# A change to a kernel

A Trainium2 kernel in Tile for eight cores. Each change is traced through the code before it is run; then its result is given, and at the end why.

## The inputs

From the reference program:

~~~python
D_MODEL = 1024
BATCH = 1
SEQ = 256
DEPTH = 2
HEAD_DIM = 64
N_GROUPS = 4
GROUP_WIDTH = D_MODEL // N_GROUPS
GROUP_HEADS = GROUP_WIDTH // HEAD_DIM
MIX_WIDTH = N_GROUPS * GROUP_WIDTH
IN_COLS = 9 * GROUP_WIDTH
MOBA_BLOCK = 256
MOBA_TOPK = 3
MOBA_QCHUNK = 16
DILATED_CFGS = ((128, 1), (512, 4), (2048, 16))
BAND = 128
CONV_WIDTH = 31
FFN_CONV_WIDTH = 3
D_FF = 2816
N_MEM = 256
ROPE_THETA = 10000.0
EPS = 1e-6
ATTN_SCALE = HEAD_DIM ** -0.5
kernel_name = 'hybrid_moba_dilated_conformer_block'
_drawn_inputs = setup_float32
def setup_float32(seed: int = 0) -> dict:
    key = jax.random.key(0)
    ks = jax.random.split(key, 24)
    f32 = jnp.float32
    def nrm(k, shape, scale):
        return jax.random.normal(k, shape, f32) * scale
    def gain(k, shape):
        return 1.0 + 0.02 * jax.random.normal(k, shape, f32)
    return {
        'x': nrm(ks[0], (BATCH, SEQ, D_MODEL), 1.0),
        'mem': nrm(ks[1], (BATCH, N_MEM, D_MODEL), 1.0),
        'norm_mix': gain(ks[2], (DEPTH, D_MODEL)),
        'w_in': nrm(ks[3], (DEPTH, D_MODEL, IN_COLS), D_MODEL ** -0.5),
        'q_norm_a': gain(ks[4], (DEPTH, HEAD_DIM)),
        'k_norm_a': gain(ks[5], (DEPTH, HEAD_DIM)),
        'q_norm_b': gain(ks[6], (DEPTH, HEAD_DIM)),
        'k_norm_b': gain(ks[7], (DEPTH, HEAD_DIM)),
        'q_norm_m': gain(ks[8], (DEPTH, HEAD_DIM)),
        'k_norm_m': gain(ks[9], (DEPTH, HEAD_DIM)),
        'mem_norm': gain(ks[10], (DEPTH, D_MODEL)),
        'w_mem_kv': nrm(ks[11], (DEPTH, D_MODEL, 2 * GROUP_WIDTH), D_MODEL ** -0.5),
        'conv_w': nrm(ks[12], (DEPTH, CONV_WIDTH, GROUP_WIDTH), CONV_WIDTH ** -0.5),
        'conv_b': nrm(ks[13], (DEPTH, GROUP_WIDTH), 0.02),
        'conv_ln_g': gain(ks[14], (DEPTH, GROUP_WIDTH)),
        'conv_ln_b': nrm(ks[15], (DEPTH, GROUP_WIDTH), 0.02),
        'w_conv_out': nrm(ks[16], (DEPTH, GROUP_WIDTH, GROUP_WIDTH), GROUP_WIDTH ** -0.5),
        'out_norm': gain(ks[17], (DEPTH, MIX_WIDTH)),
        'w_out': nrm(ks[18], (DEPTH, MIX_WIDTH, D_MODEL), MIX_WIDTH ** -0.5),
        'norm_ffn': gain(ks[19], (DEPTH, D_MODEL)),
        'w_up': nrm(ks[20], (DEPTH, D_MODEL, 2 * D_FF), D_MODEL ** -0.5),
        'ffn_conv_w': nrm(ks[21], (DEPTH, FFN_CONV_WIDTH, 2 * D_FF), FFN_CONV_WIDTH ** -0.5),
        'ffn_conv_b': nrm(ks[22], (DEPTH, 2 * D_FF), 0.02),
        'w_down': nrm(ks[23], (DEPTH, D_FF, D_MODEL), D_FF ** -0.5),
    }
def setup_float32(seed=0):
    import zlib
    import numpy as np
    out = dict(_drawn_inputs(seed))
    spreads = {}
    factors = {'q_norm_a': 7.508,
     'k_norm_a': 6.61,
     'q_norm_b': 7.186,
     'k_norm_b': 6.813,
     'q_norm_m': 5.41,
     'k_norm_m': 5.119,
     'mem_norm': 3.676,
     'conv_ln_g': 4.91,
     'conv_ln_b': 5.162,
     'out_norm': 2.747,
     'norm_ffn': 3.852,
     'ffn_conv_b': 3.697}
    for name, (base, spread) in spreads.items():
        noise = np.random.default_rng([zlib.crc32(name.encode()), seed]).standard_normal(out[name].shape)
        drawn = base * np.exp(spread * noise) if base else spread * noise
        out[name] = __import__('jax').numpy.asarray(drawn.astype(out[name].dtype))
    for name, factor in factors.items():
        out[name] = (out[name] * factor).astype(out[name].dtype)
    return out
def setup_inputs():
    return {k: jnp.asarray(v).astype(jnp.bfloat16) for k, v in setup_float32(0).items()}
~~~

## The kernel

This version passes the check below. Parts that the changes do not touch are left out, as marked.

~~~python
import numpy as np
import ml_dtypes
from concourse import mybir
import concourse.bass as bass
AF = mybir.ActivationFunctionType
ALU = mybir.AluOpType
AX = mybir.AxisListType
ET = mybir.EngineType
f32 = mybir.dt.float32
f16 = mybir.dt.float16
bf = mybir.dt.bfloat16
GROUPS = [list(range(8))]
EPS = 1e-6
# ... lines 14 to 20 left out
def _tables():
# ... lines 22 to 31 left out
    bias = []
# ... lines 33 to 41 left out
    return np.ascontiguousarray(cs), np.stack(bias), pick.astype(ml_dtypes.bfloat16)
def kernel(tc, ins, outs):
    nc = tc.nc
    V, S, P, T, D = nc.vector, nc.scalar, nc.gpsimd, nc.tensor, nc.sync
    cs_np, bias_np, pick_np = _tables()
    cs_d = nc.inline_tensor(cs_np, name="rope_cs")
# ... lines 48 to 53 stand in the diff
    def dma(out, in_, eng=None):
        i = (eng or D).dma_start(out=out, in_=in_)
        for g in gate[0] or ():
            tc.add_manual_dep(i.ins, g.ins.name, mybir.DependencyInfo(mybir.DependencyClass.Sync, mybir.DependencyReason.DATA), reason="order")
        return i
    pid = nc.partition_id()
    selfcol = pid * 64 + (pid // 4) * 512
    memcol = (pid % 4) * 64
    with tc.sbuf_pool(name="sb", bufs=1) as sb, tc.psum_pool(name="pp", bufs=1) as pp, \
            tc.manual_schedule(engines={ET.PE, ET.DVE, ET.Activation}):
        cnt = [0]
        def ps(bank, shape, dt=f32):
            cnt[0] += 1
            n = int(np.prod(shape[1:]))
            t = pp.tile([128, 512 if dt == f32 else 1024], dt, name=f"bank{bank}_{cnt[0]}", tag=f"bank{bank}")
            v = t[0 : shape[0], 0:n]
            if len(shape) == 3:
                v = v.rearrange("p (a b) -> p a b", a=shape[1])
            elif len(shape) == 4:
                v = v.rearrange("p (a b c) -> p a b c", a=shape[1], b=shape[2])
            return v
        def st(shape, dt, name):
            cnt[0] += 1
            return sb.tile(shape, dt, name=f"{name}_{cnt[0]}")
        def sc(shape, dt, name, bufs=1):
            cnt[0] += 1
            return sb.tile(shape, dt, name=f"{name}_{cnt[0]}", tag=name, bufs=bufs)
# ... lines 81 to 87 left out
        def bc_mid(ap, k):
            return ap.unsqueeze(1).to_broadcast([ap.shape[0], k, ap.shape[1]])
        def bc_in(ap, n):
            return ap.unsqueeze(2).to_broadcast([ap.shape[0], ap.shape[1], n])
        act = S.activation
        xm = st([64, 1024], bf, "xm")
        xs = st([128, 2, 1024], bf, "xs")
        idb = st([128, 128], bf, "idb")
        hcon = st([128, 3, 128], f16, "hcon")
        idh, cen0, cen1 = hcon[:, 0, :], hcon[:, 1, :], hcon[:, 2, :]
        cvm = st([16, 2, 128], bf, "cvm")
        cv = st([86, 2, 128], bf, "cv")
        gr = st([6, 2, 64], bf, "gr")
# ... lines 101 to 106 stand in the diff
        wcv = [st([128, 8, 512], bf, f"wcv{l}") for l in range(2)]
        wco = [st([128, 2, 256], bf, f"wco{l}") for l in range(2)]
        wo = [st([128, 8, 1024], bf, f"wo{l}") for l in range(2)]
        woc = [st([128, 2, 1024], bf, f"woc{l}") for l in range(2)]
        wup = [st([128, 8, 704], bf, f"wup{l}") for l in range(2)]
        wdn = [st([128, 3, 1024], bf, f"wdn{l}") for l in range(2)]
        def load_self(l, js=range(4)):
            for j in js:
                src = (selfcol, selfcol + 256, memcol + 2048, selfcol + 512)[j]
                dma(w4[l][:, :, 64 * j : 64 * j + 64],
                    ins["w_in"][l][:, bass.ds(src, 64)].rearrange("(k p) c -> p k c", p=128))
        def load_kv(l, js=range(2)):
            for j in js:
                dma(wkv[l][:, :, 64 * j : 64 * j + 64],
                    ins["w_mem_kv"][l][:, bass.ds(memcol + 256 * j, 64)].rearrange("(k p) c -> p k c", p=128))
# ... lines 122 to 128 left out
        def load_out_conv(l):
            dma(woc[l][:], ins["w_out"][l][512:768, :].rearrange("(k p) c -> p k c", p=128))
        def load_out(l, part):
            w = ins["w_out"][l]
            if part < 2:
                dma(wo[l][0:64, 4 * part : 4 * part + 4, :], w[256 * part : 256 * part + 256, :].rearrange("(k p) c -> p k c", p=64))
            else:
                dma(wo[l][64:128, 0:4, :], w[768:1024, :].rearrange("(k p) c -> p k c", p=64))
        def load_up(l, j):
            dma(wup[l][:, :, 352 * j : 352 * j + 352],
                ins["w_up"][l][:, bass.ds(pid * 352 + 2816 * j, 352)].rearrange("(k p) c -> p k c", p=128))
# ... lines 140 to 152 stand in the diff
            lambda: dma(pick[:], pick_d[bass.ds(pid // 4, 1)].rearrange("o a b c -> (o a) b c")),
            lambda: dma(csT[:], cs_d[:]),
            lambda: dma(hcon[:], idh_d[:].rearrange("p (a b) -> p a b", a=3)),
            lambda: dma(cv[18:20, :, :], ins["conv_b"].rearrange("l (r p) -> r l p", p=128)),
            lambda: dma(cv[24:86, :, :], ins["conv_w"].rearrange("l j (t p) -> (j t) l p", p=128)),
            lambda: dma(cv[20:22, :, :], ins["conv_ln_g"].rearrange("l (r p) -> r l p", p=128)),
            lambda: dma(cv[22:24, :, :], ins["conv_ln_b"].rearrange("l (r p) -> r l p", p=128)),
            lambda: dma(cv[16:18, :, :], on[:, 512:768].rearrange("l (r p) -> r l p", p=128)),
            lambda: dma(cv[0:8, :, :], ins["norm_ffn"].rearrange("l (r p) -> r l p", p=128)),
# ... lines 162 to 167 stand in the diff
            for f in small[:n]:
# ... lines 169 to 187 stand in the diff
        eps1, eps256 = eps[:, 0:1], eps[:, 1:2]
        ones = st([128, 128], bf, "ones")
        P.memset(ones[:], 2.0 ** -10)
        ones18 = st([128, 128], bf, "ones18")
        P.memset(ones18[:], 2.0 ** -18)
        onesf = st([128, 128], f32, "onesf")
        P.memset(onesf[:], 1.0)
        on256 = st([128, 128], bf, "on256")
        P.memset(on256[:], 2.0 ** -8)
        d1 = st([128, 128], bf, "d1")
        P.memset(d1[:], 0.0)
        P.memset(d1[0:64, 0:64], 2.0 ** -8)
        P.memset(d1[64:128, 64:128], 2.0 ** -8)
# ... lines 201 to 209 stand in the diff
        snd = st([128, 8, 32], f16, "snd")
        P.memset(snd[64:128, :, :], 0.0)
        def hview(key, i):
            t = hts[key][i]
            return t[:, :, 32:288] if key == "m" else t[:]
        def hk(key, k):
            return hview(key, k // 4)[:, k % 4, :]
        def warm(bank, n):
            p = ps(bank, [128, 4, 128])
            for _ in range(n):
                T.matmul(p, ones[:], bc_mid(ones[:], 4), start=True, stop=True)
# ... lines 221 to 226 stand in the diff
        gmix = st([128, 2, 8], f32, "gmix")
        V.tensor_scalar(gmix[:], gp0[:, :, 0:8], 1.0 / 16, None, ALU.mult)
        gmem = st([128, 2, 8], f32, "gmem")
        V.tensor_copy(gmem[:], gp0[:, :, 8:16])
        ssx = st([128, 2], f32, "ssx")
        junk = sc([128, 8, 4, 32], bf, "part0")
        junk = junk[:].rearrange("p a b c -> p (a b c)")
        xmT_p = ps(6, [128, 8, 64], bf)
        xps = [ps(h, [128, 4, 256], bf) for h in range(2)]
        mhT = st([128, 8, 256], f16, "mhT")
        xT = st([128, 8, 32], f32, "xT")
        idf = st([128, 128], f32, "idf")
        mh = [st([128, 8, 32], f16, f"mh{l}") for l in range(2)]
        def gather_mem(l):
            with tc.collective(replica_groups=GROUPS, shared_outs=[mhT[:]], sems=1) as cc:
                inc = cc.remote_dma_broadcast_einops(
# ... lines 243 to 268 stand in the diff
            for k in range(8):
                T.transpose(xmT_p[:, k, 0:32], xm[0:32, 128 * k : 128 * k + 128], idb[0:32, 0:32])
            V.tensor_copy(xT[:], xmT_p[:, :, 0:32])
            V.tensor_tensor(mh[1][:], mr[:], bc_in(gmem[:, 1, :], 32), ALU.mult)
        def start_ms():
            V.tensor_scalar(mcol0[:, 1, :], ssx[:], 2.0 ** -18, None, ALU.mult)
            rstd(mcol0[:, 0, :], mcol0[:, 1, :], eps256)
        def start_msb():
            V.tensor_copy(idf[:], idb[:])
            p = ps(6, [128, 256])
            for t in range(2):
# ... lines 280 to 286 stand in the diff
        cvT = st([128, 2, 86], f32, "cvT")
        fT = st([128, 2, 3, 8], f32, "fT")
        def start_tabs():
            G = ps(5, [128, 4, 2, 64])
            for j in range(4):
                T.matmul(G[:, j, :, :], pick[:, j, :], gr[:], start=True, stop=True)
            S.copy(Gs[:], G)
            def tabs(l, G):
                sw = bass.AP(G.tensor, G.offset + 64 * l + 32, [list(G.ap[0]), [128, 2], [-32, 2], [1, 32]])
                for t in range(2):
                    V.tensor_tensor(tabA[l][:, t, 0:2, :], G[:, 0:2, l, :], bc_mid(csT[:, t, 0, :], 2), ALU.mult)
# ... lines 298 to 303 left out
        def start_cv():
# ... lines 305 to 308 left out
            V.tensor_scalar(cvT[:, :, 0:8], p[:, :, 0:8], 1.0 / 16, None, ALU.mult)
        def start_fr():
            p2 = ps(7, [128, 2, 3, 8], bf)
            for l in range(2):
                for t in range(3):
                    w = min(128, 352 - 128 * t)
                    T.transpose(p2[0:w, l, t, :], fr[:, l, 128 * t : 128 * t + w], idb[0:8, 0:8])
            V.tensor_copy(fT[:, :, 0:2, :], p2[:, :, 0:2, :])
            V.tensor_copy(fT[0:96, :, 2, :], p2[0:96, :, 2, :])
        C_FFN, C_ON, C_ONC, C_CB, C_LG, C_LB, C_CW = 0, 8, 16, 18, 20, 22, 24
        kmT = [st([64, 256], f16, f"kmT{l}") for l in range(2)]
# ... lines 320 to 328 stand in the diff
                kv = o["kv"]
                kf = o["kf"] = sc([128, 2, 128], f16, "kf")
                S.copy(kf[:], kv)
                sq = sc([128, 2, 64], f32, "ksq")
                V.tensor_tensor(sq[:], kf[:, :, 0:64], kf[:, :, 0:64], ALU.mult)
                o["ss"] = sc([128, 2], f32, "kss")
                V.tensor_reduce(o["ss"][:], sq[:], AX.X, ALU.add)
                rstd(o["ss"][:], o["ss"][:], eps1, 1.0 / 64)
                vmm[l] = kf[:, :, 64:128]
            def norm():
                kn = sc([128, 2, 64], f16, "kn")
                for t in range(2):
                    V.scalar_tensor_tensor(kn[:, t, :], o["kf"][:, t, 0:64], o["ss"][:, t : t + 1], Gs[:, 3, l, :], ALU.mult, ALU.mult)
                kp = ps(b1, [64, 256], f16)
                for t in range(2):
                    T.transpose(kp[:, 128 * t : 128 * t + 128], kn[:, t, :], idh)
                S.copy(kmT[l][:], kp)
            return proj, stats, norm
        def mix(l, x, extra=()):
# ... lines 348 to 350 left out
            def a_proj0():
                o["pq"] = [ps(2 + t, [128, 256]) for t in range(2)]
                for k in range(4):
                    for t in range(2):
                        T.matmul(o["pq"][t], hk("m", k)[:, 128 * t : 128 * t + 128], w4[l][:, k, :], start=(k == 0), stop=False)
            def a_proj1():
                for t in range(2):
                    for k in range(4, 8):
                        T.matmul(o["pq"][t], hk("m", k)[:, 128 * t : 128 * t + 128], w4[l][:, k, :], start=False, stop=(k == 7))
            def a_ms():
                o["e"] = sc([128, 2], f32, "ae")
                if l == 0:
# ... lines 363 to 376 stand in the diff
                sq = o["sq", t] = sc([128, 3, 64], f32, f"asq{t}")
                act(sq[:], qf[:, 0:3, :], AF.Square)
            def a_rope(t):
                qf = o["qf", t]
                t1 = o["t1", t] = sc([128, 3, 64], f16, f"t1{t}")
                V.tensor_tensor(t1[:], qf[:, 0:3, :], tabA[l][:, t, :, :], ALU.mult)
                t2 = o["t2", t] = sc([128, 2, 64], f16, f"t2{t}")
                pa = qf[:, 0:2, :]
                swapped = bass.AP(pa.tensor, pa.offset + 32, [list(pa.ap[0]), [64, 2], [-32, 2], [1, 32]])
# ... lines 386 to 392 left out
            def a_qn(t):
                qn = o["qn", t] = sc([128, 3, 64], f16, f"qn{t}")
                V.tensor_tensor(qn[:], o["t1", t][:], bc_in(o["ss", t][:], 64), ALU.mult)
                o["tp", t] = ps(t, [64, 2, 128], f16)
                for j in range(2):
                    T.transpose(o["tp", t][:, j, :], qn[:, j, :], idh)
                if t == 0:
                    o["tm"] = ps(7, [64, 2, 128], f16)
                T.transpose(o["tm"][:, t, :], qn[:, 2, :], idh)
            def a_v():
# ... lines 403 to 405 left out
            def a_qkT(t):
                if t == 0:
                    o["qT"] = sc([64, 2, 128], f16, "qT")
                    o["kT"] = sc([64, 2, 128], f16, "kT")
                if t == 0:
                    S.copy(o["qT"][:, t, :], o["tp", t][:, 0, :])
                    S.copy(o["kT"][:, t, :], o["tp", t][:, 1, :])
                else:
                    V.tensor_copy(o["qT"][:, t, :], o["tp", t][:, 0, :])
                    V.tensor_copy(o["kT"][:, t, :], o["tp", t][:, 1, :])
# ... lines 416 to 430 stand in the diff
            RNG = ((0, 128), (128, 384), (384, 640))
            def a_max(i):
                a, b = RNG[i]
                lp = o["lp", i]
                if i < 2:
                    V.tensor_tensor_reduce(out=o["lg"][:, a:b], in0=lp, in1=bias[:, a:b], scale=-1.0, scalar=1e38,
                                           op0=ALU.add, op1=ALU.min, accum_out=o["nm"][:, i : i + 1])
                    e = act(o["pr"][:, a:b], o["lg"][:, a:b], AF.Exp, bias=o["nm"][:, i : i + 1], scale=-1.0, accum_out=o["sm"][:, i : i + 1])
                    gate[0] = [e]
                else:
                    V.tensor_reduce(o["nm"][:, 2:3], lp, AX.X, ALU.max, negate=True)
                    act(o["pr"][:, a:b], lp, AF.Exp, bias=o["nm"][:, 2:3], accum_out=o["sm"][:, 2:3])
# ... lines 443 to 445 left out
                V.tensor_scalar(o["pr"][:, a:b], o["pr"][:, a:b], o["ars"][:, i : i + 1], None, ALU.mult)
# ... lines 447 to 453 left out
                    V.tensor_copy(o["pT"][:, a:b, :], o["pt", i])
                else:
                    S.copy(o["pT"][:, a:b, :], o["pt", i])
            def a_pv(i):
                v, pT = o["v"], o["pT"]
# ... lines 459 to 470 left out
            def a_send():
                rcv = o["rcv"] = sc([128, 8, 32], f16, "rcv")
                with tc.collective(replica_groups=GROUPS, shared_outs=[rcv[:]], sems=1) as cc:
                    inc = cc.remote_dma_broadcast_einops(rcv[:], snd[:], remote_sem=cc.sems[0], rearrange="R p S f -> S p R f")
                    cc.wait_inc(cc.sems[0], inc, acquire=[rcv[:]])
            def c_win(i):
                if i == 0:
                    o["win"] = sc([128, 8, 64], f16, "win")
                V.tensor_copy(o["win"][:, 4 * i : 4 * i + 4, :], hts["m"][i][:, :, bass.ds(pid * 32, 64)])
            def c_proj(i):
                if i == 0:
                    o["cp"] = ps(4, [128, 4, 64])
                    o["cmm"] = bank_group()
                for k in range(4 * i, 4 * i + 4):
                    for c in range(4):
# ... lines 486 to 492 stand in the diff
            def c_val():
                v = o["cv"] = sc([128, 2, 64], f32, "cval")
                V.tensor_tensor(v[:], o["cp"][:, 0:2, :], bc_mid(o["rw"][:], 2), ALU.mult)
            def sigmoid(g):
# ... lines 497 to 504 stand in the diff
                V.tensor_tensor(u[:], o["cv"][:], o["g"][:], ALU.mult)
                o["prod"] = sc([128, 62, 32], f16, "prod")
            def c_prod(n):
                j0, j1, eng = TAPS[n]
                ua = o["u"][:]
                cw = cvT[:, l, C_CW : C_CW + 62]
                src = bass.AP(ua.tensor, ua.offset + 2 + j0, [list(ua.ap[0]), [1, j1 - j0], [64, 2], [1, 32]])
                eng.tensor_tensor(
                    o["prod"][:, 2 * j0 : 2 * j1, :].rearrange("p (j t) r -> p j t r", t=2),
                    src,
                    cw[:, 2 * j0 : 2 * j1].rearrange("p (j t) -> p j t", t=2).unsqueeze(3).to_broadcast([128, j1 - j0, 2, 32]),
                    ALU.mult,
                )
            CSUM = (0, 3, 1, 2, 4)
            def c_sum(n):
                if n == 0:
                    o["cz"] = ps(5, [128, 512])
                j0, j1, _ = TAPS[CSUM[n]]
                for j in range(j0, j1):
                    T.matmul(o["cz"][:, 0:64], idh, o["prod"][:, 2 * j : 2 * j + 2, :], start=(n == 0 and j == j0), stop=(n == 4 and j == j1 - 1))
# ... lines 525 to 527 left out
            def c_y():
# ... lines 529 to 542 left out
            def c_ln():
# ... lines 544 to 549 left out
            def c_out():
# ... lines 551 to 559 left out
            def c_mm():
# ... lines 561 to 570 left out
            def c_fin():
# ... lines 572 to 574 left out
            def p_sq():
# ... lines 576 to 589 left out
                rstd(o["rs"][:], gp, eps1)
            def p_mm():
                rs, og = o["rs"], o["og"]
                mx = sc([128, 8, 32], f16, "mx")
                V.tensor_tensor(mx[:, 0:4, :], og[:, 0:4, :], bc_mid(rs[:, 0, :], 4), ALU.mult)
                V.tensor_tensor(mx[0:64, 4:8, :], og[0:64, 4:8, :], bc_mid(rs[0:64, 1, :], 4), ALU.mult)
                o["wp"] = ps(3, [128, 8, 32])
                mm = bank_group()
                for r in range(8):
# ... lines 599 to 657 stand in the diff
        def all_gather(key, h, mo):
            ms = msm if key == "m" else msf
            dst = [hview(key, i).rearrange("p k (R f) -> p k R f", R=8) for i in range(2)]
            outs_ = [t[:] for t in hts[key]] + [ms[:]]
            with tc.collective(replica_groups=GROUPS, shared_outs=outs_, sems=3) as cc:
                inc = []
# ... lines 664 to 674 stand in the diff
            xn = sc([128, 8, 32], f32, "xn", 2)
            sq = sc([128, 8, 32], bf, "nsq")
            h = [sc([128, 4, 32], f16, "h", 4) for _ in range(2)]
# ... lines 678 to 701 stand in the diff
            def up(i, half):
                t, gv = divmod(i, 2)
                w = W[t]
                if half == 0:
                    ups[i] = ps(i % 2, [128, 256])
                c0 = 352 * gv + 128 * t
                for k in range(4 * half, 4 * half + 4):
                    T.matmul(ups[i][0:w, :], wup[l][:, k, c0 : c0 + w], hk("f", k), start=(k == 0), stop=(k == 7))
            def evac(i):
                w = W[i // 2]
                V.tensor_tensor(ub[i][0:w, 2:258], ups[i][0:w, :], msf[0:w, :], ALU.mult)
            def conv(i):
                t, gv = divmod(i, 2)
# ... lines 715 to 721 stand in the diff
                else:
                    hs[t] = sc([128, 256], bf, f"fh{t}")
                    V.scalar_tensor_tensor(hs[t][0:w, :], cps[i][0:w, :], fT[0:w, l, t, 7:8], hs["a", t][0:w, :], ALU.add, ALU.mult)
            S.preload_act_table_set(SILU)
# ... lines 726 to 752 left out
            for b in range(4):
# ... lines 754 to 756 left out
                src = acc[b].rearrange("p k (s r) -> p k s r", s=8)
# ... lines 758 to 761 left out
            with tc.collective(replica_groups=GROUPS, shared_outs=[t[:] for t in rcv], sems=2) as cc:
                inc = []
                for i in range(2):
                    inc.append(cc.remote_dma_broadcast_einops(rcv[i][:], part[i][:], remote_sem=cc.sems[i], rearrange="R p S k f -> S p R k f"))
                for i in range(2):
                    cc.wait_inc(cc.sems[i], inc[i], acquire=[rcv[i][:]])
            in_wait()
            return rcv
        def summed(rcv):
            out = []
            for i in range(2):
                p = ps(i, [128, 4, 32])
                for r in range(8):
                    T.matmul(p, idb[:], rcv[i][:, r, :, :], start=(r == 0), stop=(r == 7))
                out.append(p)
            return out
        def halves(wp):
# ... lines 779 to 805 stand in the diff
        load_self(1)
# ... lines 807 to 816 stand in the diff
        rcv = ffn(0, mem_in_wait)
        x = residual(x, summed(rcv), gmix[:, 1, :], "m")
        load_out_conv(1)
        load_out(1, 1)
        load_out(1, 2)
        load_up(1, 0)
        mn()
        wp, x = mix(1, x)
# ... lines 825 to 832 stand in the diff
                p = ps(2 + i, [128, 2, 128])
                for b in range(2):
                    for q in range(2):
                        c = 64 * i + 32 * q
# ... lines 837 to 839 left out
        full = [xs[64 * i : 64 * i + 64, :, :].rearrange("p a (b c) -> p (a b) c", c=256) for i in range(2)]
        xo = st([128, 2, 128], bf, "xo")
# ... lines 842 to 849 left out
        with tc.collective(replica_groups=GROUPS, shared_outs=full, sems=2) as cc:
            inc = []
            for i in range(2):
                inc.append(cc.remote_dma_broadcast_einops(full[i], xo[64 * i : 64 * i + 64, :, :].rearrange("p a b -> p (a b)"), remote_sem=cc.sems[i], repeat="R p f -> S p R f"))
            for i in range(2):
                cc.wait_inc(cc.sems[i], inc[i], acquire=[full[i]])
# ... lines 856 to 858 left out
~~~

## The check

Each version is built for the chip and then run in the instruction-level simulator with its race detector on. The run must end, and the outputs must be finite and agree with the reference within bounds. A version can fail by a data race, a semaphore race, a deadlock, NaN or inf, wrong values, a read of memory that it has not written, or a refusal by the build. The simulator fills memory that was never written with NaN and refuses most reads of bytes that still belong to an earlier tile. Tile gives a tile its slot at its first write; tiles of one tag take their slots in the order in which the code first writes them, while other ready work may be reordered; a deadlock over slots is found when the kernel is built. The race detector takes semaphore waits and drains, with what follows from them, as order. Queue order serves between TensorE's matmuls and transposes, except in the row-tile case below; on another engine it does not order a compute instruction's write after an earlier compute instruction's read, whatever the distance. It also counts as data races, when nothing orders them, two engines on one PSUM bank and 32-partition quadrant, reads included; two matmuls from different row tiles of one tiling mode into one bank and quadrant; and two Pool instructions in which different Q7 cores both read or both write the same 16 partitions, the cores being counted from each operand's start partition. A wait on an engine's compute instruction covers its earlier compute instructions. Most reads of SBUF or PSUM bytes last written under another tensor's name are refused, padding included.

## Change 1, to the kernel above

~~~diff
--- before.py
+++ after.py
@@ -48,6 +48,10 @@
     bias_d = nc.inline_tensor(bias_np, name="att_bias")
     pick_d = nc.inline_tensor(pick_np, name="gain_pick")
     id_np = np.concatenate([np.eye(128), -np.full((128, 128), 2.0 ** -8), np.eye(128) - 2.0 ** -8], 1)
+    mask_np = np.zeros((128, 40), np.float32)
+    for p in range(128):
+        mask_np[p, [p // 32, 4 + p // 32, 8 + p % 32]] = 1.0
+    mask_d = nc.inline_tensor(mask_np, name="row_masks")
     idb_d = nc.inline_tensor(np.eye(128).astype(ml_dtypes.bfloat16), name="ident_b")
     idh_d = nc.inline_tensor(id_np.astype(np.float16), name="ident_h")
     gate = [None]
@@ -101,6 +105,8 @@
         pick = st([6, 4, 128], bf, "pick")
         csT = st([128, 2, 2, 64], f32, "csT")
         bias = st([128, 384], f32, "bias")
+        masks = st([128, 40], f32, "masks")
+        own8, own32 = masks[:, 0:8], masks[:, 8:40]
         fr = st([8, 2, 352], bf, "fr")
         w4 = [st([128, 8, 256], bf, f"w4{l}") for l in range(2)]
         wkv = [st([128, 8, 128], bf, f"wkv{l}") for l in range(2)]
@@ -140,13 +146,12 @@
         def load_down(l):
             dma(wdn[l][:, 0:2, :], ins["w_down"][l][bass.ds(pid * 352, 256), :].rearrange("(k p) c -> p k c", p=128))
             dma(wdn[l][0:96, 2, :], ins["w_down"][l][bass.ds(pid * 352 + 256, 96), :])
+        dma(idb[:], idb_d[:], S)
         dma(cvm[0:8, :, :], ins["norm_mix"].rearrange("l (r p) -> r l p", p=128), S)
-        dma(idb[:], idb_d[:], S)
         dma(cvm[8:16, :, :], ins["mem_norm"].rearrange("l (r p) -> r l p", p=128), S)
-        dma(xm[32:64, :], ins["mem"][0])
         dma(xs[:, 0, :], ins["x"][0][0:128, :])
         dma(xs[:, 1, :], ins["x"][0][128:256, :])
-        dma(xm[0:32, :], ins["x"][0][bass.ds(pid * 32, 32), :])
+        dma(xm[32:64, :], ins["mem"][0])
         on = ins["out_norm"]
         small = [lambda j=j, nm=nm: dma(gr[j : j + 1, :, :], ins[nm].rearrange("(o l) d -> o l d", o=1)) for j, nm in enumerate(GAINS)]
         small += [
@@ -162,6 +167,7 @@
             lambda: dma(cv[8:16, :, 0:64], on[:, 0:512].rearrange("l (r p) -> r l p", p=64)),
             lambda: dma(cv[8:12, :, 64:128], on[:, 768:1024].rearrange("l (r p) -> r l p", p=64)),
             lambda: dma(cv[12:16, :, 64:128], on[:, 768:1024].rearrange("l (r p) -> r l p", p=64)),
+            lambda: dma(masks[:], mask_d[:]),
             lambda: dma(bias[:], bias_d[bass.ds(pid // 4, 1), :, :].rearrange("a p c -> (a p) c")),
         ]
         def some(n):
@@ -169,19 +175,23 @@
                 f()
             del small[:n]
         S.preload_act_table_set(LNEXP)
-        for j in range(4):
-            load_self(0, (j,))
-            some(2)
-        for j in range(2):
-            load_kv(0, (j,))
-            some(2)
+        load_self(0)
+        some(8)
+        dma(xm[0:32, :], ins["x"][0][bass.ds(pid * 32, 32), :])
+        load_kv(0)
+        some(1)
         load_conv(0, (0,))
-        some(4)
+        some(2)
         load_conv(0, (1,))
-        some(9)
+        some(10)
         load_conv(0, (2,))
         load_out_conv(0)
         load_out(0, 0)
+        for l in range(2):
+            for gv in range(2):
+                off = pid * 352 + 2816 * gv
+                dma(fr[3 * gv : 3 * gv + 3, l, :], ins["ffn_conv_w"][l][:, bass.ds(off, 352)])
+                dma(fr[6 + gv : 7 + gv, l, :], ins["ffn_conv_b"][l : l + 1, bass.ds(off, 352)])
         eps = st([128, 2], f32, "eps")
         P.memset(eps[:, 0:1], EPS)
         P.memset(eps[:, 1:2], EPS / 256)
@@ -201,9 +211,9 @@
         hts = {"m": [st([128, 4, 288], f16, f"htm{h}") for h in range(2)], "f": [st([128, 4, 256], f16, f"htf{h}") for h in range(2)]}
         for h in range(2):
             P.memset(hts["m"][h][:, :, 0:32], 0.0)
-        msm = st([128, 2, 288], f32, "msm")
+        msm = st([128, 9, 34], f32, "msm")
         msf = st([128, 256], f32, "msf")
-        P.memset(msm[:, :, 0:32], 1.0)
+        P.memset(msm[:, 0, :], 1.0)
         ub = [st([128, 258], f16, f"ub{i}") for i in range(6)]
         for i in range(6):
             P.memset(ub[i][:, 0:2], 0.0)
@@ -221,6 +231,7 @@
         def rstd(out, src, bias_ap, scale=1.0):
             act(out, src, AF.Ln, bias=bias_ap, scale=scale)
             act(out, out, AF.Exp, scale=-0.5)
+        warm(5, 5)
         gp0 = ps(7, [128, 2, 16], bf)
         for l in range(2):
             T.transpose(gp0[:, l, :], cvm[:, l, :], idb[0:16, 0:16])
@@ -243,26 +254,26 @@
                     mhT[:].rearrange("p k (R f) -> p k R f", R=8), mh[l][:], remote_sem=cc.sems[0], repeat="R p k f -> S p k R f")
                 cc.wait_inc(cc.sems[0], inc, acquire=[mhT[:]])
         for k in range(8):
+            T.transpose(xps[k // 4][:, k % 4, 0:128], xs[:, 0, 128 * k : 128 * k + 128], idb[:])
+        act(junk, xs[:, 0, :], AF.Square, accum_out=ssx[:, 0:1])
+        for k in range(8):
             T.transpose(xmT_p[:, k, 32:64], xm[32:64, 128 * k : 128 * k + 128], idb[32:64, 32:64])
         sq0 = st([128, 8, 32], bf, "sq0")
         act(sq0[:], xmT_p[:, :, 32:64], AF.Square)
+        for k in range(8):
+            T.transpose(xps[k // 4][:, k % 4, 128:256], xs[:, 1, 128 * k : 128 * k + 128], idb[:])
         mp0 = ps(7, [128, 32])
         for k in range(8):
             T.matmul(mp0, ones[:], sq0[:, k, :], start=(k == 0), stop=(k == 7))
-        for k in range(8):
-            T.transpose(xps[k // 4][:, k % 4, 0:128], xs[:, 0, 128 * k : 128 * k + 128], idb[:])
         rm = st([128, 32], f32, "rm")
         rstd(rm[:], mp0, eps1)
+        for k in range(4):
+            V.tensor_scalar(hk("m", k), xps[0][:, k, :], gmix[:, 0, k : k + 1], None, ALU.mult)
+            act(hk("m", k + 4), xps[1][:, k, :], AF.Copy, scale=gmix[:, 0, k + 4 : k + 5])
         mr = sc([128, 8, 32], f32, "rog")
         V.tensor_tensor(mr[:], xmT_p[:, :, 32:64], bc_mid(rm[:], 8), ALU.mult)
         V.tensor_tensor(mh[0][:], mr[:], bc_in(gmem[:, 0, :], 32), ALU.mult)
         gather_mem(0)
-        act(junk, xs[:, 0, :], AF.Square, accum_out=ssx[:, 0:1])
-        for k in range(8):
-            T.transpose(xps[k // 4][:, k % 4, 128:256], xs[:, 1, 128 * k : 128 * k + 128], idb[:])
-        for k in range(4):
-            V.tensor_scalar(hk("m", k), xps[0][:, k, :], gmix[:, 0, k : k + 1], None, ALU.mult)
-            act(hk("m", k + 4), xps[1][:, k, :], AF.Copy, scale=gmix[:, 0, k + 4 : k + 5])
         act(junk, xs[:, 1, :], AF.Square, accum_out=ssx[:, 1:2])
         mcol0 = st([128, 2, 2], f32, "mcol0")
         def start_own():
@@ -280,7 +291,7 @@
                 ids = st([128, 128], f32, f"ids{t}")
                 V.tensor_scalar(ids[:], idf[:], mcol0[:, 0, t : t + 1], None, ALU.mult)
                 T.matmul(p[:, 128 * t : 128 * t + 128], onesf[:], ids[:], start=True, stop=True)
-            V.tensor_copy(msm[:, 0, 32:288], p)
+            V.tensor_copy(msm[:, 1:9, 0:32], p.rearrange("p (a b) -> p a b", a=8))
         tabA = [st([128, 2, 3, 64], f16, f"tabA{l}") for l in range(2)]
         tabB = [st([128, 2, 2, 64], f16, f"tabB{l}") for l in range(2)]
         Gs = st([128, 4, 2, 64], f32, "Gs")
@@ -320,9 +331,11 @@
         vmm = [None, None]
         def mem_steps(l, b0, b1):
             o = {}
-            def proj():
-                kv = o["kv"] = ps(b0, [128, 2, 128])
-                for t in range(2):
+            def proj(ts=range(2)):
+                if 0 in ts:
+                    o["kv"] = ps(b0, [128, 2, 128])
+                kv = o["kv"]
+                for t in ts:
                     for k in range(8):
                         T.matmul(kv[:, t, :], mhT[:, k, 128 * t : 128 * t + 128], wkv[l][:, k, :], start=(k == 0), stop=(k == 7))
             def stats():
@@ -363,14 +376,12 @@
                     o["rv"] = mcol0[:, 0, :]
                     V.tensor_scalar(o["e"][:], mcol0[:, 1, :], EPS / 256, EPS, ALU.add, ALU.mult)
                 else:
-                    p = ps(7, [128, 2, 2])
-                    for a in range(2):
-                        for t in range(2):
-                            T.matmul(p[:, a, t : t + 1], msm[0:1, a, 32 + 128 * t : 160 + 128 * t], onesf[0:1, 0:1], start=True, stop=True)
-                    V.tensor_scalar(o["e"][:], p[:, 1, :], EPS / 256, EPS, ALU.add, ALU.mult)
-                    rv = sc([128, 2], f32, "arv")
-                    V.tensor_copy(rv[:], p[:, 0, :])
-                    o["rv"] = rv[:]
+                    mc = sc([128, 2, 8], f32, "amc")
+                    V.tensor_tensor(mc[:], msm[:, 1:9, 32:34].rearrange("p r a -> p a r"), bc_mid(own8, 2), ALU.mult)
+                    mv = sc([128, 2, 2], f32, "amv")
+                    V.tensor_reduce(mv[:], mc[:].rearrange("p a (t q) -> p a t q", t=2), AX.X, ALU.add)
+                    V.tensor_scalar(o["e"][:], mv[:, 1, :], EPS / 256, EPS, ALU.add, ALU.mult)
+                    o["rv"] = mv[:, 0, :]
             def a_ev(t):
                 qf = o["qf", t] = sc([128, 4, 64], f16, f"qf{t}")
                 S.copy(qf[:].rearrange("p a b -> p (a b)"), o["pq"][t])
@@ -416,15 +427,15 @@
                     o["qmT"] = sc([64, 1, 128], f16, "qmT")
                     S.copy(o["qmT"][:], o["tm"][:, bass.ds(pid // 4, 1), :])
             def a_s0():
+                for n, s in (("lg", [128, 384]), ("nm", [128, 3]), ("sm", [128, 3]), ("ars", [128, 3])):
+                    o[n] = sc(s, f32, n)
+                o["pr"] = sc([128, 640], f16, "pr")
+                o["pT"] = sc([128, 5, 128], f16, "pT")
                 o["lp", 0] = ps(2, [128, 128])
                 T.matmul(o["lp", 0], o["qT"][:, 0, :], o["kT"][:, 0, :], start=True, stop=True)
             def a_s1():
                 o["lp", 1] = ps(3, [128, 256])
                 T.matmul(o["lp", 1], o["qT"][:, 1, :], o["kT"][:].rearrange("p a b -> p (a b)"), start=True, stop=True)
-                for n, s in (("lg", [128, 384]), ("nm", [128, 3]), ("sm", [128, 3]), ("ars", [128, 3])):
-                    o[n] = sc(s, f32, n)
-                o["pr"] = sc([128, 640], f16, "pr")
-                o["pT"] = sc([128, 5, 128], f16, "pT")
             def a_s2():
                 o["lp", 2] = ps(6, [128, 256])
                 T.matmul(o["lp", 2], o["qmT"][:, 0, :], kmT[l][:], start=True, stop=True)
@@ -486,7 +497,7 @@
                         o["cmm"](o["cp"][:, c, :], wcv[l][:, k, 128 * c : 128 * c + 128], o["win"][:, k, :], stop=(k == 7))
             def c_gate():
                 rw = o["rw"] = sc([128, 64], f32, "rw")
-                V.tensor_copy(rw[:], msm[:, 0, bass.ds(pid * 32, 64)])
+                V.tensor_copy(rw[:].rearrange("p (a b) -> p a b", a=2), msm[:, bass.ds(pid, 2), 0:32])
                 g = o["g"] = sc([128, 2, 64], f32, "cg")
                 V.tensor_tensor(g[:], o["cp"][:, 2:4, :], bc_mid(rw[:], 2), ALU.mult)
                 V.tensor_scalar(g[:], g[:], CLAMP, None, ALU.max)
@@ -497,8 +508,14 @@
                 act(g, g, AF.Exp, scale=-1.0)
                 act(g, g, AF.Ln, bias=1.0)
                 act(g, g, AF.Exp, scale=-1.0)
-            def c_sig():
-                sigmoid(o["g"][:])
+            def c_sig(i):
+                g = o["g"][:]
+                if i == 0:
+                    act(g, g, AF.Exp, scale=-1.0)
+                elif i == 1:
+                    act(g, g, AF.Ln, bias=1.0)
+                else:
+                    act(g, g, AF.Exp, scale=-1.0)
             TAPS = ((0, 6, V), (6, 12, V), (12, 17, V), (17, 24, P), (24, 31, P))
             def c_u():
                 u = o["u"] = sc([128, 2, 64], f16, "cu")
@@ -599,59 +616,61 @@
                     n = 128 if r < 4 else 64
                     for d in range(8):
                         mm(o["wp"][:, d, :], wo[l][0:n, r, 128 * d : 128 * d + 128], mx[0:n, r, :], stop=(r == 7))
+            c = 5.0 if l == 0 else 0.0
             add(0.0, a_proj0)
             add(0.1, lambda: c_win(0))
             add(0.73, a_proj1)
             add(0.75, lambda: c_win(1))
             add(1.35, lambda: a_ev(0))
-            add(1.5, lambda: c_proj(0))
-            add(1.7, lambda: c_proj(1))
+            add(1.4, a_ms)
+            add(1.5 + c, lambda: c_proj(0))
+            add(1.7 + c, lambda: c_proj(1))
             add(1.8, lambda: a_ev(1))
             add(1.9, lambda: a_rope(0))
-            add(2.1, a_ms)
             add(2.2, lambda: a_red(0))
             add(2.4, lambda: a_rope(1))
+            add(2.5 + c, c_gate)
+            add(2.51 + c, lambda: c_sig(0))
             add(2.6, lambda: a_red(1))
-            add(2.7, c_gate)
-            add(2.75, c_sig)
-            add(2.8, lambda: a_qn(0))
-            add(2.9, c_val)
-            add(3.2, lambda: a_qkT(0))
-            add(3.3, a_s0)
-            add(3.4, lambda: a_qn(1))
-            add(3.5, a_v)
-            add(3.7, lambda: a_qkT(1))
-            add(3.8, c_u)
-            add(3.85, lambda: c_prod(3))
-            add(3.86, lambda: c_prod(4))
+            add(2.65 + c, lambda: c_sig(1))
+            add(2.7, lambda: a_qn(0))
+            add(2.72 + c, lambda: c_sig(2))
+            add(2.8 + c, c_val)
+            add(2.9, lambda: a_qkT(0))
+            add(3.0, a_s0)
+            add(3.1, lambda: a_qn(1))
+            add(3.2 + c, c_u)
+            add(3.21 + c, lambda: c_prod(3))
+            add(3.22 + c, lambda: c_prod(4))
+            add(3.25, lambda: a_qkT(1))
+            add(3.3, lambda: a_max(0))
+            add(3.35 + c, lambda: c_prod(0))
             add(3.9, a_s1)
             add(3.95, a_s2)
-            add(4.0, lambda: a_max(0))
-            add(4.1, lambda: c_prod(0))
-            add(4.4, lambda: a_max(1))
+            add(4.3, lambda: a_max(1))
+            add(4.5, a_v)
+            add(4.6 + c, lambda: c_prod(1))
             add(4.7, lambda: a_max(2))
             add(4.8, lambda: a_pn(0))
+            add(4.85 + c, lambda: c_prod(2))
             add(5.0, lambda: a_pT(0))
             add(5.05, lambda: a_pv(0))
-            add(5.1, lambda: c_sum(0))
             add(5.2, lambda: a_pn(1))
-            add(5.3, lambda: c_prod(1))
             add(5.4, lambda: a_pn(2))
+            for n in range(5):
+                add(5.45 + n / 100 + c, lambda n=n: c_sum(n))
             add(5.6, lambda: a_pT(1))
             add(5.7, lambda: a_pT(2))
             add(5.8, lambda: a_pv(2))
             add(5.9, lambda: a_pv(1))
             add(6.0, a_send)
-            add(6.05, lambda: c_prod(2))
-            for n in range(1, 5):
-                add(6.1 + n / 100, lambda n=n: c_sum(n))
-            add(6.5, c_y)
-            add(7.0, c_ln)
-            add(7.5, c_out)
-            add(8.0, c_mm)
-            add(8.2, p_sq)
-            add(8.5, c_fin)
-            add(9.2, p_mm)
+            add(6.5 + c, c_y)
+            add(7.0 + c, c_ln)
+            add(7.2 if l else 11.7, p_sq)
+            add(7.5 + c, c_out)
+            add(8.0 + c, c_mm)
+            add(8.3 if l else 12.6, p_mm)
+            add(8.5 + c, c_fin)
             for _, _, f in sorted(steps, key=lambda s: (s[0], s[1])):
                 f()
             return o["wp"], o["xc"][:]
@@ -664,11 +683,10 @@
                 for i in range(2):
                     inc.append(cc.remote_dma_broadcast_einops(dst[i], h[i][:], remote_sem=cc.sems[i], repeat="R p k f -> S p k R f"))
                 if key == "m":
-                    dm = msm[:, :, 32:288].rearrange("p a (R f) -> p a R f", R=8)
-                    inc.append(cc.remote_dma_broadcast_einops(dm, mo[:], remote_sem=cc.sems[2], repeat="R p a f -> S p a R f"))
+                    inc.append(cc.remote_dma_broadcast_einops(msm[:, 1:9, :], mo[:], remote_sem=cc.sems[2], repeat="R p f -> S p R f"))
                 else:
                     dm = msf[:].rearrange("p (R f) -> p R f", R=8)
-                    inc.append(cc.remote_dma_broadcast_einops(dm, mo[:, 0, :], remote_sem=cc.sems[2], repeat="R p f -> S p R f"))
+                    inc.append(cc.remote_dma_broadcast_einops(dm, mo[:, 0:32], remote_sem=cc.sems[2], repeat="R p f -> S p R f"))
                 for i in range(3):
                     cc.wait_inc(cc.sems[i], inc[i], acquire=[outs_[i]])
         def residual(x, delta, g, key):
@@ -678,24 +696,28 @@
             hs = [slice(0, 4), slice(4, 8)]
             for i in range(2):
                 V.tensor_tensor(xn[:, hs[i], :], x[:, hs[i], :], delta[i], ALU.add)
-            gate[0] = [V.tensor_tensor(h[i][:], xn[:, hs[i], :], bc_in(g[:, hs[i]], 32), ALU.mult) for i in range(2)]
+            for i in range(2):
+                V.tensor_tensor(h[i][:], xn[:, hs[i], :], bc_in(g[:, hs[i]], 32), ALU.mult)
             act(sq[:], xn[:], AF.Square)
             warm(5, 2)
             p = ps(6, [128, 32])
             for k in range(8):
                 T.matmul(p, ones18[:], sq[:, k, :], start=(k == 0), stop=(k == 7))
-            mo = sc([128, 2, 32], f32, "mo", 2)
-            rstd(mo[:, 0, :], p, eps256)
+            mo = sc([128, 34], f32, "mo", 2)
+            act(mo[:, 0:32], p, AF.Ln, bias=eps256)
+            gate[0] = [act(mo[:, 0:32], mo[:, 0:32], AF.Exp, scale=-0.5)]
             if key == "m":
-                V.tensor_copy(mo[:, 1, :], p)
+                jk = sc([128, 2, 32], f32, "jk")
+                for a, src in ((1, p), (0, mo[:, 0:32])):
+                    gate[0].append(V.tensor_tensor_reduce(out=jk[:, a, :], in0=src, in1=own32, scale=1.0, scalar=0.0,
+                                                          op0=ALU.mult, op1=ALU.add, accum_out=mo[:, 32 + a : 33 + a]))
             all_gather(key, h, mo)
             warm(5, 5)
             return xn[:]
-        dg = st([128, 18, 128], bf, "dg")
         def prep_diag(l, t):
             w = min(128, 352 - 128 * t)
             src = fT[0:w, l, t, 0:6].unsqueeze(2).to_broadcast([w, 6, w])
-            V.tensor_tensor(dg[0:w, 6 * t : 6 * t + 6, 0:w], bc_mid(idb[0:w, 0:w], 6), src, ALU.mult)
+            P.tensor_tensor(dg[l][0:w, 6 * t : 6 * t + 6, 0:w], bc_mid(idb[0:w, 0:w], 6), src, ALU.mult)
         def ffn(l, in_wait):
             W = [min(128, 352 - 128 * t) for t in range(3)]
             ups, cps, hs = {}, {}, {}
@@ -715,7 +737,7 @@
                 w = W[t]
                 cps[i] = ps(2 + i % 2, [128, 256])
                 for j in range(3):
-                    T.matmul(cps[i][0:w, :], dg[0:w, 6 * t + 3 * gv + j, 0:w], ub[i][0:w, j : j + 256], start=(j == 0), stop=(j == 2))
+                    T.matmul(cps[i][0:w, :], dg[l][0:w, 6 * t + 3 * gv + j, 0:w], ub[i][0:w, j : j + 256], start=(j == 0), stop=(j == 2))
                 if gv == 0:
                     hs["a", t] = sc([128, 256], f16, f"fa{t}")
                     act(hs["a", t][0:w, :], cps[i][0:w, :], AF.Silu, bias=fT[0:w, l, t, 6:7])
@@ -779,27 +801,30 @@
             return [wp[:, 0:4, :], wp[:, 4:8, :]]
         more_tabs = []
         mp, mt, mn = mem_steps(0, 6, 7)
+        dg = [None, None]
+        def diag(l):
+            dg[l] = st([128, 18, 128], bf, f"dg{l}")
+            for t in range(3):
+                prep_diag(l, t)
         extra = [
             (0.5, 0, lambda: more_tabs.append(start_tabs())),
-            (0.8, 1, start_ms),
-            (2.0, 2, start_msb),
-            (1.85, 3, start_own),
-            (2.65, 4, start_cv),
-            (3.55, 5, mp),
-            (3.6, 6, mt),
-            (3.94, 7, mn),
-            (6.9, 8, lambda: more_tabs[0](1)),
-            (4.1, 9, lambda: load_out(0, 1)),
-            (6.01, 10, lambda: load_out(0, 2)),
-            (6.02, 11, lambda: load_up(0, 0)),
-            (6.03, 12, lambda: load_up(0, 1)),
+            (1.2, 1, start_ms),
+            (2.65, 5, lambda: mp((0,))),
+            (3.3, 6, lambda: mp((1,))),
+            (3.35, 7, mt),
+            (3.94, 8, mn),
+            (5.0, 2, start_msb),
+            (5.1, 3, start_own),
+            (5.2, 4, start_cv),
+            (6.01, 9, lambda: load_out(0, 1)),
+            (6.02, 10, lambda: load_out(0, 2)),
+            (6.03, 11, lambda: load_up(0, 0)),
+            (6.04, 12, lambda: load_up(0, 1)),
+            (8.0, 13, lambda: more_tabs[0](1)),
+            (8.25, 14, start_fr),
+            (8.3, 15, lambda: diag(0)),
         ]
         wp, x = mix(0, xT[:], extra)
-        for l in range(2):
-            for gv in range(2):
-                off = pid * 352 + 2816 * gv
-                dma(fr[3 * gv : 3 * gv + 3, l, :], ins["ffn_conv_w"][l][:, bass.ds(off, 352)])
-                dma(fr[6 + gv : 7 + gv, l, :], ins["ffn_conv_b"][l : l + 1, bass.ds(off, 352)])
         x = residual(x, halves(wp), cvT[:, 0, C_FFN : C_FFN + 8], "f")
         load_down(0)
         gather_mem(1)
@@ -807,10 +832,8 @@
         load_kv(1)
         load_conv(1)
         load_out(1, 0)
-        start_fr()
-        for t in range(3):
-            prep_diag(0, t)
-        mp, mt, mn = mem_steps(1, 2, 3)
+        diag(1)
+        mp, mt, mn = mem_steps(1, 2, 6)
         def mem_in_wait():
             mp()
             mt()
@@ -825,8 +848,6 @@
         load_up(1, 1)
         x = residual(x, halves(wp), cvT[:, 1, C_FFN : C_FFN + 8], "f")
         load_down(1)
-        for t in range(3):
-            prep_diag(1, t)
         xr = st([128, 2, 128], f32, "xr")
         def turn_x():
             for i in range(2):
~~~

### Trace

**Step 1. Hunks in order.**
- New constant `mask_np` [128,40] and DRAM `mask_d`.
- New tile `masks` with views `own8` and `own32`.
- Start-up DMAs reordered; `xm[0:32]` loads later; `masks` joins `small`; the `fr` loads move to start-up.
- `msm` becomes [128, 9, 34], with slot 0 set to 1.0.
- `warm(5, 5)` is added on bank 5.
- The start-up transposes, squares and `hk` writes are reordered (banks 0, 1, 6, 7).
- `start_msb` writes `msm[:, 1:9, 0:32]`.
- `proj` is split by `ts`.
- `a_ms` for layer 1 uses `own8` on DVE in place of bank 7 matmuls.
- The small attention tiles move from `a_s1` to `a_s0`.
- `c_gate` reads `msm` by slot; `c_sig` is split in three.
- The step times of `mix` change, with offset `c` = 5.0 for layer 0.
- `all_gather` and `residual` use `mo` [128,34].
- `dg` becomes one tile per layer, filled on Pool.
- `extra` gets new times; `start_own` goes from 1.85 to 5.1, `mp` from 3.55 to 2.65 and 3.3, and `start_msb` from 2.0 to 5.0.
- `mem_steps(1, 2, 6)` replaces `(1, 2, 3)`.

**Step 2. Masks.** Is each column of `masks` written before it is read? The list `small` holds six `gr` loads plus 14 more, 20 in all. The calls `some(8)`, `some(1)`, `some(2)`, `some(10)` take up to 21, so `masks` and `bias` are both issued. Row p has ones at p//32, 4+p//32 and 8+p%32, so `own32` selects f = p%32, and `own8` selects r = p//32 and r = 4+p//32. For p = 0, 70 and 127: f = 0, 6, 31 and r = 0/4, 2/6, 3/7. Sound.

**Step 3. `msm` geometry.** Do the readers agree with the writers? Rank r lands in slot r+1. The old window was columns 32·pid to 32·pid+63 of a row padded by 32, which is slots pid and pid+1. `msm[:, bass.ds(pid, 2), 0:32]` gives the same: pid 0 gets the ones slot and rank 0; pid 7 gets slots 7 and 8, inside nine. Columns 32:34 of slots 1 to 8 are read only under `l == 1`, after the gather of `mo[:]` with all 34 columns. In layer 0 `a_ms` takes `mcol0`.

**Step 4. `mo` for key "m".** `accum_out=mo[:, 32 + a : 33 + a]` gives `src[p, p%32]`. Both sources hold the same row on every partition, because `ones18` is a full-width matmul. In `a_ms`, `mc` reduced over q gives rank 4t + p//32, which is token 128t + p. Only one input of each DVE instruction is in PSUM (`p`), as the Trainium skill's PSUM page requires. For key "f" only `mo[:, 0:32]` is sent, and all of it is written. The values match.

**Step 5. Pool `prep_diag`.** Operands `idb`, `fT` and `dg[l]` are all in SBUF, so the no-PSUM rule for GpSimd is kept. For t = 2, w = 96 and `fT[0:96, :, 2, :]` is written by `start_fr` at 8.25, before `diag(0)` at 8.3. Nothing wrong here.

**Step 6. Conv order for layer 0.** `c_gate` is at 7.5, after `start_msb` at 5.0. `start_cv` at 5.2 writes `cvT`, and `c_prod(3)` at 8.21 reads it. `c_prod(1)` at 9.6 and `c_prod(2)` at 9.85 precede `c_sum` from 10.45. `p_mm` at 12.6 now precedes `c_mm` at 13.0; the bank of `c_mm` is left out, so nothing is concluded there.

**Step 7. Banks by tag, layer 0.** `ps` makes each tile with `tag=f"bank{bank}"` in a pool with `bufs=1`, so a new tile of one bank cannot take the slot until every accessor of the previous tile has finished.
- Bank 7: `mp0` is read by `rstd` in the prologue. `tm` is written at 2.7 and 3.1 and read by the last `a_qkT` at 3.25. `kp` comes at 3.94. No crossing.
- Bank 6 in code order: `xmT_p` is first written in the prologue by `T.transpose(xmT_p[:, k, 32:64], ...)`. Then come `kv` at 2.65, because `mem_steps(0, 6, 7)` sets b0 = 6; `lp 2` at 3.95 by `ps(6, [128, 256])`; and `p` of `start_msb` at 5.0.

Is `xmT_p` finished by 2.65? Its prologue readers are `sq0` and `mr`. `start_own` also uses it: `T.transpose(xmT_p[:, k, 0:32], xm[0:32, ...])`, then `V.tensor_copy(xT[:], xmT_p[:, :, 0:32])`. The new list has `(5.1, 3, start_own)`.

**Step 8. Following that.** The steps run in sorted order. At 2.65 `mp((0,))` executes `o["kv"] = ps(b0, [128, 2, 128])` and issues `T.matmul(kv[:, 0, :], ...)`, k = 0 to 7. Its first write needs the bank 6 slot, still held by `xmT_p`. The slot is freed only after the eight transposes and the copy of `start_own`, traced at 5.1. PE is in `tc.manual_schedule(engines={ET.PE, ET.DVE, ET.Activation})`, so those transposes stay behind the `kv` matmul. The matmul waits for a release, the release waits for the transposes, and the transposes wait behind the matmul.

Could the old times have held the same crossing? They had `start_own` at 1.85, `start_msb` at 2.0 and `mp` at 3.55, so the last use of `xmT_p` came before the second bank 6 tile. The crossing is new. Splitting `mp` does not help, since its t = 0 half is the first writer. Two further bank 6 tiles, at 3.95 and 5.0, also precede 5.1.

**Step 9. Remaining places.** `kv` is read by `stats` at 3.35, before `lp 2` at 3.95. `a_max(2)` at 4.7 reads `lp 2` before `start_msb` at 5.0. In layer 1, `mem_steps(1, 2, 6)` puts `kp` on bank 6 at the later `mn()`. `mr` has tag "rog" and is read by `start_own` at 5.1; the other writers of that tag are left out. `start_cv`'s bank is not printed either.

**Step 10. Weighing.** The masks, the `msm` layout and the Pool diagonals hold. The bank 6 cycle does not depend on data or on timing, and is met while slots are assigned at build. The forecast is a deadlock: `kv` on bank 6 waits for `xmT_p`, whose last accessors stand behind it on TensorE.

Verdict before the run: it deadlocks (chance of passing: 4 in 100).

### Result

The version deadlocked.

~~~text
concourse.bass_interp.DeadlockException: Deadlock detected!
Tile bank6_91_374 (needed by I-375, InstMatmult from kernel.py::340) is waiting for a slot of tag 'bank6' of pool 'pp' (bufs=1); all of that tag's slots are held by bank6_54_237.
If the tiles on a line above must be live at the same time, raise bufs= for their tag or give some of them another tag.
Core 0, ins I-376, InstMatmult from kernel.py::340 deadlocked waiting for instruction I-375, InstMatmult from kernel.py::340 to start in instruction I-376
Core 0, ins I-377, InstMatmult from kernel.py::340 deadlocked waiting for instruction I-376, InstMatmult from kernel.py::340 to start in instruction I-377
Core 0, ins I-386, InstMatmult from kernel.py::409 deadlocked waiting for instruction I-382, InstMatmult from kernel.py::340 to start in instruction I-386
Core 0, ins I-387, InstMatmult from kernel.py::409 deadlocked waiting for instruction I-386, InstMatmult from kernel.py::409 to start in instruction I-387
Core 0, ins I-389, InstMatmult from kernel.py::412 deadlocked waiting for instruction I-387, InstMatmult from kernels/tile_own_f
~~~

## Trying a fix

Steps 7 and 8 found it: `bank6_91_374` is `kv`, first written at 2.65 by I-375; `bank6_54_237` is `xmT_p`, kept by `start_own` at 5.1. Its last use must precede 2.65, so only that time moves. The message is cut after I-389.

~~~diff
--- before.py
+++ after.py
@@ -815,5 +815,5 @@
             (3.94, 8, mn),
             (5.0, 2, start_msb),
-            (5.1, 3, start_own),
+            (2.64, 3, start_own),
             (5.2, 4, start_cv),
             (6.01, 9, lambda: load_out(0, 1)),
~~~

At 2.64 the eight transposes and the copy into `xT` precede the first `kv` matmul, so bank 6 is released before its next writer. `start_own` opens no tile, and `mr` and `gmem` exist since the prologue. The bank 6 tiles at 3.95 and 5.0 follow the last reads of their predecessors. The remaining risk is a hidden crossing on an unprinted bank: `start_cv` at 5.2 beside `a_pv`, or `p_mm` between `c_mm` and `c_fin` in layer 1. Chance of passing: 70 in 100.

The patched version passed the check.

The patched version passed, which confirms that moving `start_own` ahead of `kv` cures the fault; it was not run on a chip. The run met no crossing on the unprinted banks that the forecast named. The patch gives up the late place of `start_own`: its transposes, which need the later load of `xm[0:32]`, again stand ahead of the `kv` matmuls on TensorE. Another way, which was not run, would be to open a new bank 6 tile inside `start_own` at 5.1 for its transposes, so that `xmT_p` ends in the prologue.

## Why change 1 failed

The deciding rule comes from the code and the message: `ps` gives each bank one tag in a pool with `bufs=1`, so a second tile of `bank6` waits for the last accessor of the first, and `manual_schedule` keeps TensorE's instructions in the order written. Before the change, `start_own` at 1.85 ended the use of `xmT_p` ahead of `start_msb` at 2.0 and `mp` at 3.55.

On a chip. The build stops while the instructions are being ordered, so no program exists and nothing reaches a chip.

The trace in hindsight. The forecast of a deadlock was right. Steps 7 and 8 decided it, and they hold.

Step 9 left open the other writers of tag "rog" and the bank of `start_cv`; step 6 left open the bank of `c_mm`. The patched version keeps the times of `start_cv` and `c_mm` and passes. It reads `mr` in `start_own` at 2.64 instead of 5.1, so its run does not test the later read. No second fault appeared.

To carry over. When steps in a fixed-order schedule are given new times, list the tiles of each one-slot tag by first write, and look for accesses to the earlier tile, late helper closures included, that are traced after the next tile's first write. Such an access closes a cycle when it stands behind that write on an engine kept in order, or depends on an instruction that does.
